# A change to a kernel

A Trainium2 kernel in Tile for eight cores. Each change is traced through the code before it is run; then its result is given, and at the end why.

## The inputs

From the reference program:

~~~python
D_MODEL = 1024
BATCH = 1
SEQ = 1024
DEPTH = 1
CHUNK = 64
N_META = 16
EPS = 1e-6
ATT_HEADS = 8
ATT_KV_HEADS = 2
ATT_HEAD_DIM = 64
WINDOW = 128
WINDOW_CHUNKS = WINDOW // CHUNK
GLA_HEADS = 4
GLA_DK = 64
GLA_DV = 128
GLA_GATE_RANK = 16
GLA_GATE_TEMP = 16.0
D_FF = 2816
ATT_Q = ATT_HEADS * ATT_HEAD_DIM
ATT_KV = ATT_KV_HEADS * ATT_HEAD_DIM
GLA_QK = GLA_HEADS * GLA_DK
GLA_V = GLA_HEADS * GLA_DV
SPLITS = (ATT_Q, ATT_KV, ATT_KV, GLA_QK, GLA_QK, GLA_V, GLA_V, GLA_GATE_RANK, D_MODEL, D_MODEL)
D_IN = ATT_Q + 2 * ATT_KV + 2 * GLA_QK + 2 * GLA_V + GLA_GATE_RANK + 2 * D_MODEL
kernel_name = "hybrid_swa_sink_alibi_gla_macaron_meta"
_drawn_inputs = setup_float32
def setup_float32(seed: int = 0) -> dict:
    key = jax.random.key(0)
    ks = jax.random.split(key, 24)
    f32 = jnp.float32
    def nrm(k, shape, scale):
        return jax.random.normal(k, shape, f32) * scale
    def gain(k, shape):
        return 1.0 + 0.02 * jax.random.normal(k, shape, f32)
    return {
        "x": nrm(ks[0], (BATCH, SEQ, D_MODEL), 1.0),
        "meta_tokens": nrm(ks[1], (N_META, D_MODEL), 1.0),
        "ffn1_norm": gain(ks[2], (DEPTH, D_MODEL)),
        "ffn1_w_gate": nrm(ks[3], (DEPTH, D_MODEL, D_FF), D_MODEL ** -0.5),
        "ffn1_w_up": nrm(ks[4], (DEPTH, D_MODEL, D_FF), D_MODEL ** -0.5),
        "ffn1_w_down": nrm(ks[5], (DEPTH, D_FF, D_MODEL), D_FF ** -0.5),
        "mix_norm": gain(ks[6], (DEPTH, D_MODEL)),
        "w_in": nrm(ks[7], (DEPTH, D_MODEL, D_IN), D_MODEL ** -0.5),
        "gla_gate_w": nrm(ks[8], (DEPTH, GLA_GATE_RANK, GLA_QK), GLA_GATE_RANK ** -0.5),
        "gla_gate_b": nrm(ks[9], (DEPTH, GLA_QK), 0.1),
        "gla_out_norm": gain(ks[10], (DEPTH, GLA_DV)),
        "att_sinks": nrm(ks[11], (DEPTH, ATT_HEADS), 1.0),
        "w_branch_att": nrm(ks[12], (DEPTH, ATT_Q, D_MODEL), ATT_Q ** -0.5),
        "w_branch_gla": nrm(ks[13], (DEPTH, GLA_V, D_MODEL), GLA_V ** -0.5),
        "w_out": nrm(ks[14], (DEPTH, D_MODEL, D_MODEL), D_MODEL ** -0.5),
        "ffn2_norm": gain(ks[15], (DEPTH, D_MODEL)),
        "ffn2_w_gate": nrm(ks[16], (DEPTH, D_MODEL, D_FF), D_MODEL ** -0.5),
        "ffn2_w_up": nrm(ks[17], (DEPTH, D_MODEL, D_FF), D_MODEL ** -0.5),
        "ffn2_w_down": nrm(ks[18], (DEPTH, D_FF, D_MODEL), D_FF ** -0.5),
        "final_norm": gain(ks[19], (D_MODEL,)),
    }
def setup_float32(seed=0):
    import zlib
    import numpy as np
    out = dict(_drawn_inputs(seed))
    spreads = {}
    factors = {'ffn1_norm': 5.711,
     'mix_norm': 4.098,
     'gla_gate_b': 3.993,
     'gla_out_norm': 8.0,
     'att_sinks': 64.0,
     'ffn2_norm': 20.742,
     'final_norm': 8.045}
    for name, (base, spread) in spreads.items():
        noise = np.random.default_rng([zlib.crc32(name.encode()), seed]).standard_normal(out[name].shape)
        drawn = base * np.exp(spread * noise) if base else spread * noise
        out[name] = __import__('jax').numpy.asarray(drawn.astype(out[name].dtype))
    for name, factor in factors.items():
        out[name] = (out[name] * factor).astype(out[name].dtype)
    return out
def setup_inputs():
    return {k: jnp.asarray(v).astype(jnp.bfloat16) for k, v in setup_float32(0).items()}
~~~

## The kernel

This version passes the check below. Parts that the changes do not touch are left out, as marked.

~~~python
import numpy as np
from concourse import bass, mybir
from concourse.libnrt import (
    PhysicalAddress,
    get_dma_mask_from_physical,
    logical_to_physical_core_id,
)
F32 = mybir.dt.float32
BF16 = mybir.dt.bfloat16
F32R = mybir.dt.float32r
AF = mybir.ActivationFunctionType
ALU = mybir.AluOpType
ET = mybir.EngineType
EPS = 1e-6
NEG = -1.0e30
DEPTH = 3
def input_shard_spec():
    return {
        "x": (None, ("core_a", "core_b"), None),
        "meta_tokens": (("core_a", "core_b"), None),
        "ffn1_w_gate": (None, None, "hbm"),
        "ffn1_w_up": (None, None, "hbm"),
        "ffn1_w_down": (None, "hbm", None),
        "ffn2_w_gate": (None, None, "hbm"),
        "ffn2_w_up": (None, None, "hbm"),
        "ffn2_w_down": (None, "hbm", None),
    }
def _target(arm, rank):
    lg = arm.logical - arm.logical % 8 + rank
    ph = logical_to_physical_core_id(lg, arm.node_id_4, trn_type="TRN2")
    pa = PhysicalAddress.from_phys(ph)
    return pa, get_dma_mask_from_physical(arm.pa.phys, ph)
def _mask_between(arm, src, dst):
    base = arm.logical - arm.logical % 8
    s = logical_to_physical_core_id(base + src, arm.node_id_4, trn_type="TRN2")
    d = logical_to_physical_core_id(base + dst, arm.node_id_4, trn_type="TRN2")
    return get_dma_mask_from_physical(s, d)
def _bits(mask):
    return bin(mask).count("1")
def kernel(tc, ins, outs):
    nc = tc.nc
    out = outs[0]
    PE, ACT, DVE, POOL, SP = nc.tensor, nc.scalar, nc.vector, nc.gpsimd, nc.sync
# ... lines 44 to 58 left out
    for r in range(8):
        rk[r, :, 0] = NEG if r == 0 else 0.0
        rk[r, :, 1:8] = (np.arange(7) < r).astype(np.float32)[None, :]
        rk[r, :, 24 + r % 2] = 1.0
# ... lines 63 to 67 left out
    with pool_w as W, pool_a as A, pool_p as P, tc.manual_schedule():
        def sb(shape, dt, tag, bufs=1):
            return A.tile(shape, dt, tag=tag, name=tag, bufs=bufs)
        def ps():
            return P.tile([128, 512], F32, tag="mm", name="mm", bufs=6)
        def pt():
            return P.tile([128, 8, 128], BF16, tag="tr", name="tr", bufs=2)
        bulk = []
        def after(inst, other):
            tc.add_manual_dep(
                inst, other.name,
                mybir.DependencyInfo(mybir.DependencyClass.Sync, mybir.DependencyReason.DATA), reason="pace the weight stream",
            )
        marks = {}
        def wload(dst, src, depth=DEPTH):
            d = SP.dma_start(out=dst, in_=src)
            if len(bulk) >= depth:
                after(d.ins, bulk[-depth])
            bulk.append(d.ins)
        x = ins["x"]
        wg = W.tile([128, 8, 1408], BF16, tag="wg", name="wg1")
        wu = W.tile([128, 8, 1408], BF16, tag="wu", name="wu1")
        wd = W.tile([128, 11, 1024], BF16, tag="wd", name="wd1")
        def wview(n):
            return tuple(ins[f"ffn{n}_w_{w}"][0].rearrange("(k p) n -> p k n", p=128) for w in ("gate", "up", "down"))
# ... lines 93 to 101 left out
        ACT.preload_act_table_set("silu_and_others")
        SP.dma_start(out=identt[:], in_=id_d[:, :])
        SP.dma_start(out=xin[:, 1, :], in_=x[0, 128:256, :])
        POOL.dma_start(out=g1row[:], in_=ins["ffn1_norm"][0].rearrange("(k p) -> k p", p=128))
        POOL.dma_start(out=metai[:], in_=ins["meta_tokens"][:, :])
        for w_, d_ in ((wg, g_d), (wu, u_d)):
            for k in (0, 4):
                SP.dma_start(out=w_[:, k : k + 4, 0:256], in_=d_[:, k : k + 4, 0:256])
        pid_s = SP.partition_id()
        SP.dma_start(out=rkt[:], in_=rk_d[bass.ds(pid_s, 1), :, :].rearrange("o p f -> (o p) f"))
        pid_v = DVE.partition_id()
        own_c = bass.ds((pid_v % 2) * 128, 128)
# ... lines 114 to 122 left out
        def wt(shape, tag, name):
            return W.tile(shape, BF16, tag=tag, name=name)
        sect = ((1792, 2320), (512, 1280), (1280, 1792), (0, 512), (2320, 3344), (3344, 4368))
        wis = [wt([128, 8, b - a], "wi%d" % i, "wi%d" % i) for i, (a, b) in enumerate(sect)]
        def wi(k, c0, c1):
            for t, (a, b) in zip(wis, sect):
                if a <= c0 and c1 <= b:
                    return t[:, k, c0 - a : c1 - a]
            raise ValueError((c0, c1))
# ... lines 132 to 134 left out
        for a, b in ((0, 3), (3, 6), (6, 9), (9, 11)):
            wload(wd[:, a:b, :], d_d[:, a:b, :])
        SP.dma_start(out=cstt[:], in_=cst_d[:, :])
        gatew = sb([17, 256], BF16, "gatew")
        SP.dma_start(out=gatew[0:16, :], in_=ins["gla_gate_w"][0])
        SP.dma_start(out=gatew[16:17, :], in_=ins["gla_gate_b"][:, :])
        sinkt = sb([128, 8], BF16, "sinkt")
        SP.dma_start(out=sinkt[:], in_=ins["att_sinks"][0].partition_broadcast(128))
        goutt = sb([128, 128], BF16, "goutt")
        SP.dma_start(out=goutt[:], in_=ins["gla_out_norm"][0].partition_broadcast(128))
        gft = sb([128, 512], BF16, "gft")
        gft4 = sb([128, 256], BF16, "gft4")
# ... lines 147 to 159 left out
        def extra(t, a, k):
            return t[:, 8192 + a : 8192 + a + k * 128].rearrange("p (k n) -> p k n", k=k)
# ... lines 162 to 192 left out
        for c in range(4):
            SP.dma_start(out=gft4[c * 32 : c * 32 + 32, :], in_=ins["final_norm"][c * 256 : c * 256 + 256].partition_broadcast(32))
        for c in range(2):
            SP.dma_start(out=gft[c * 64 : c * 64 + 64, :], in_=ins["final_norm"][c * 512 : c * 512 + 512].partition_broadcast(64))
        rcv1 = sb([128, 8, 128], BF16, "rcv1")
        evm = sb([128, 8, 32], BF16, "evm")
# ... lines 199 to 202 left out
        rb2 = sb([128, 2, 128], F32, "rb2")
        cc_guard = tc.collective(
            replica_groups=[list(range(8))],
            shared_outs=[rcv1[:], evm[:], kvp[:], every[:], xg2[:], rb2[:]],
            sems=8,
        )
        with cc_guard as cc:
            sem = list(cc.sems)
            def pair_send(pieces, wait=True):
                for arm in tc.SwitchCoreId([ET.Pool], n=256):
                    me = arm.logical % 8
                    pa, mask_ = _target(arm, me ^ 1)
                    for dst, src, s in pieces:
                        cc.remote_dma(dst, src, remote_sem=s, pid=pa.pnc, routing_id=pa.rid, dma_engine_mask=mask_)
                for dst, src, s in pieces if wait else ():
                    cc.wait_inc(s, 16, acquire=[dst])
            def ring_send(dst, src, s):
                for arm in tc.SwitchCoreId([ET.Pool], n=256):
                    me = arm.logical % 8
                    pa, mask_ = _target(arm, (me + 1) % 8)
                    cc.remote_dma(dst, src, remote_sem=s, pid=pa.pnc, routing_id=pa.rid, dma_engine_mask=mask_)
                    cc.wait_inc(s, _bits(_mask_between(arm, (me + 7) % 8, me)), acquire=[dst])
            ones_b = sb([128, 128], BF16, "ones_b")
            POOL.memset(ones_b[:], 1.0)
# ... lines 227 to 232 left out
            def powrs(dst, src, n, width):
                t = sb(list(src.shape), F32, "powt", bufs=2)
                POOL.tensor_scalar(out=t[:], in0=src, scalar1=1.0 / n, scalar2=EPS, op0=ALU.mult, op1=ALU.add)
                POOL.tensor_tensor(out=dst, in0=t[:], in1=mhalf[0 : src.shape[0], 0:width], op=ALU.pow)
# ... lines 237 to 239 left out
            def bcast(dst, col, n):
                dg = sb([128, 128], F32R, "diag", bufs=2) if n == 128 else sb([16, 16], F32R, "diagm")
                DVE.tensor_scalar(out=dg[0:n, 0:n], in0=ident[0:n, 0:n], scalar1=col, scalar2=None, op0=ALU.mult)
                PE.matmul(dst, ones_f[0:n, :], dg[0:n, 0:n], start=True, stop=True)
# ... lines 244 to 247 left out
            def bc(col, n):
                return col.unsqueeze(2).to_broadcast([128, 4, n])
            def ptm(name):
                return P.tile([128, 8, 128], BF16, tag="mm", name=name, bufs=6)
# ... lines 252 to 256 left out
            for t, a in ((0, 0), (0, 1), (1, 0), (2, 0), (1, 1)):
                for i in range(4 if t < 2 else 8):
                    k = a * 4 + i
                    if t == 2:
                        PE.transpose(pxm[:, k // 2, k % 2 * 4 : k % 2 * 4 + 4], metai[:, k * 128 : (k + 1) * 128], ident[0:4, 0:4])
                    else:
                        PE.transpose(px[t][a][:, i, :], xin[:, t, k * 128 : (k + 1) * 128], ident)
            pxmv = pxm[:, 0:4, 0:8].rearrange("p a (b n) -> p a b n", b=2)
            gmv = gcol[:, 0:8].rearrange("p (a b) -> p a b", b=2).unsqueeze(3).to_broadcast([128, 4, 2, 4])
            xgm = xg[:, :, 256:260].rearrange("p (a b) n -> p a b n", b=2)
            def xg_out(t, a):
                ks = slice(a * 4, a * 4 + 4)
                DVE.tensor_tensor(out=xg[:, ks, t * 128 : t * 128 + 128], in0=px[t][a][:, 0:4], in1=bc(gcol[:, ks], 128), op=ALU.mult)
# ... lines 270 to 283 left out
            def h1_part(t, a):
                ks = slice(a * 4, a * 4 + 4)
                if t == 1:
                    DVE.tensor_scalar(out=h1[:, ks, 0:128], in0=px[1][a][:, 0:4], scalar1=rkt[:, 25:26], scalar2=None, op0=ALU.mult)
                else:
                    DVE.scalar_tensor_tensor(
                        out=h1[:, ks, 0:128], in0=px[0][a][:, 0:4], scalar=rkt[:, 24:25], in1=h1[:, ks, 0:128], op0=ALU.mult, op1=ALU.add,
                    )
# ... lines 292 to 294 left out
            def ffn_mm(p, wgu, i, f, rhs_of, c0, c1):
                for k in range(8):
                    PE.matmul(p[:, c0:c1], wgu(i, k, f), rhs_of(k), start=(k == 0), stop=(k == 7))
            def ffn_act(pg, pu, n, r, hdst):
                tg = sb([128, 272], F32, "sc", bufs=3)
                DVE.tensor_tensor(out=tg[:, 0:n], in0=pg[:, 0:n], in1=r, op=ALU.mult)
                sg = sb([128, 272], BF16, "sg", bufs=2)
                ACT.activation(out=sg[:, 0:n], in_=tg[:, 0:n], func=AF.Silu)
                su = sb([128, 272], BF16, "su", bufs=2)
                DVE.scalar_tensor_tensor(out=su[:, 0:n], in0=pu[:, 0:n], scalar=0.5, in1=r, op0=ALU.mult, op1=ALU.mult)
                for dst, c in hdst:
                    DVE.tensor_tensor(out=dst, in0=su[:, c], in1=sg[:, c], op=ALU.mult)
            def h_dst(f):
                return [(hT[:, f, 0:128], own_c), (hT[:, f, 128:256], par_c), (hT[:, f, 256:260], slice(256, 260))]
            w1 = lambda i, k, f: (wg, wu)[i][:, k, f * 128 : (f + 1) * 128]
            first = []
            for f in range(11):
                pg, pu = ps(), ps()
                ffn_mm(pg, w1, 0, f, lambda k: xg[:, k, :], 0, 260)
                ffn_mm(pu, w1, 1, f, lambda k: xg[:, k, :], 0, 260)
                if f == 0:
                    first = [(pg, pu)]
# ... lines 317 to 344 left out
            def down_mm(m, fs):
                for f in fs:
                    PE.matmul(pd[m][:, 0:132], wd[:, f, m * 128 : (m + 1) * 128], hT[:, f, 128:260], start=(f == 0), stop=(f == 10))
            for m in range(8):
# ... lines 349 to 352 left out
                elif m > 1:
                    pd.append(ps())
                down_mm(m, range(10 if m < 2 else 0, 11))
                p_ = pd[m]
                gate_i = ACT.activation(out=snd1[:, m, :], in_=p_[:, 0:128], func=AF.Copy)
                add_i = DVE.tensor_tensor(out=sndm[:, m, :], in0=p_[:, 128:132], in1=h1[:, m, 128:132], op=ALU.add)
                DVE.scalar_tensor_tensor(out=bias[:, m, :], in0=dist_t, scalar=-(2.0 ** -(m + 1)), in1=msk[:], op0=ALU.mult, op1=ALU.add)
                if m == 3:
                    pair_send([(rcv1[:, 0:4, :], snd1[:, 0:4, :], sem[0])])
            pair_send([(rcv1[:, 4:8, :], snd1[:, 4:8, :], sem[1])], False)
            cc.remote_dma_broadcast_einops(evm[:], sndm[:].rearrange("p k i -> p (k i)"), remote_sem=sem[7], repeat="R p f -> S p R f")
            cc.wait_inc(sem[1], 16, acquire=[rcv1[:, 4:8, :]])
            u = sb([128, 8, 144], BF16, "u")
            sq = sb([128, 8, 144], BF16, "sq")
            after(bulk[marks["wi2"]], add_i.ins)
            DVE.tensor_tensor(out=h1[:, 0:4, 0:128], in0=h1[:, 0:4, 0:128], in1=rcv1[:, 0:4, :], op=ALU.add)
            POOL.tensor_tensor(out=h1[:, 4:8, 0:128], in0=h1[:, 4:8, 0:128], in1=rcv1[:, 4:8, :], op=ALU.add)
            cc.wait_inc(sem[7], 16, acquire=[evm[:]])
            evmv = evm[:].rearrange("p (r s) (k i) -> p s k r i", s=2, k=8)
            POOL.tensor_tensor(out=h1[:, :, 128:144].rearrange("p k (r i) -> p k r i", i=4), in0=evmv[:, 0], in1=evmv[:, 1], op=ALU.add)
            def u_out(m):
                DVE.tensor_scalar(out=u[:, m, 0:128], in0=h1[:, m, 0:128], scalar1=gcol[:, 8 + m : 9 + m], scalar2=None, op0=ALU.mult)
# ... lines 375 to 388 left out
            def pst():
                return P.tile([128, 512], F32, tag="tr", name="trf", bufs=2)
            def sumsq(sq, n):
                p_ = pst()
                for k in range(8):
                    PE.matmul(p_[:, 0:1], sq[:, k, 0:128], ones_b[:, 0:1], start=(k == 0), stop=(k == 7))
                if n > 128:
                    for k in range(8):
                        PE.matmul(p_[0 : n - 128, 1:2], sq[:, k, 128:n], ones_b[:, 0:1], start=(k == 0), stop=(k == 7))
                return p_
            def rstd_cols(p_, n):
                w = 2 if n > 128 else 1
                c = sb([128, 2], F32, "ncol", bufs=2)
                POOL.memset(c[:], 1.0)
                DVE.tensor_copy(out=c[:, 0:1], in_=p_[:, 0:1])
                if n > 128:
                    DVE.tensor_copy(out=c[0 : n - 128, 1:2], in_=p_[0 : n - 128, 1:2])
                powrs(c[:, 0:w], c[:, 0:w], 1024, w)
                return c
            def rstd_rows(c, n):
                p_ = pst()
                bcast(p_[:, 0:128], c[:, 0:1], 128)
                if n > 128:
                    bcast(p_[:, 128:n], c[0 : n - 128, 1:2], n - 128)
                return p_
            def proj_fm(dst, cols, n0, n1):
                for k in range(8):
                    PE.matmul(dst, cols(k), u[:, k, n0:n1], start=(k == 0), stop=(k == 7))
            def proj_tm(dst, c0, c1, t0, t1):
                for k in range(8):
                    PE.matmul(dst, u[:, k, t0:t1], wi(k, c0, c1), start=(k == 0), stop=(k == 7))
            def wcols(c0, c1):
                return lambda k: wi(k, c0, c1)
            pga = ps()
            proj_tm(pga[:, 144:272], 640, 768, 0, 128)
# ... lines 424 to 437 left out
            def rbx(k, n=128):
                return rb[:, 0:n].unsqueeze(1).to_broadcast([128, k, n])
            paq = [ps(), ps()]
            def aq_mm(i):
                for j in range(2):
                    proj_fm(paq[i][:, j * 128 : j * 128 + 128], wcols(i * 256 + j * 128, i * 256 + j * 128 + 128), 0, 128)
# ... lines 444 to 449 left out
            after(bulk[marks["wi5"]], gate_i.ins)
            ring_send(kvp[:], kvo[:], sem[5])
            pz = ps()
            pzv = pz[:, 0:288].rearrange("p (b n) -> p b n", b=2)
# ... lines 454 to 458 left out
            def aq_out(i):
                DVE.scalar_tensor_tensor(
                    out=aq[:, 2 * i : 2 * i + 2, :], in0=paq[i][:, 0:256].rearrange("p (a n) -> p a n", a=2), scalar=0.125, in1=rbx(2),
                    op0=ALU.mult, op1=ALU.mult,
                )
# ... lines 464 to 500 left out
            def kcat_own(g):
                for t in range(2):
                    DVE.tensor_tensor(
                        out=kcat[t * 64 : t * 64 + 64, g, 128:272], in0=pk[g * 64 : g * 64 + 64, 0:144],
                        in1=rb[g * 64 : g * 64 + 64, :], op=ALU.mult,
                    )
# ... lines 507 to 515 left out
            def gq_mm(b):
                proj_fm(pgq[:, b * 128 : (b + 1) * 128], wcols(768 + b * 128, 896 + b * 128), 0, 128)
# ... lines 518 to 551 left out
            def score_mm(h, alloc=ps):
                rows = slice((h % 2) * 64, (h % 2) * 64 + 64)
                p_ = alloc()
                PE.matmul(p_[:, 0:272], aq[rows, h // 2, :], kcat[rows, h // 4, :], start=True, stop=True)
                return p_
            def score_out(h, p_):
                sc = sb([128, 272], F32, "sc", bufs=3)
                DVE.tensor_tensor_reduce(
                    out=sc[:], in0=p_[:, 0:272], in1=bias[:, h, :], scale=-1.0, scalar=nsink[:, h : h + 1],
                    op0=ALU.add, op1=ALU.min, accum_out=nmx[:, h : h + 1],
                )
                ACT.activation(out=pb[:, h, :], in_=sc[:], func=AF.Exp, scale=-1.0, bias=nmx[:, h : h + 1], accum_out=sm_[:, h : h + 1])
# ... lines 564 to 592 left out
            POOL.memset(ball[:], 0.0)
            cc.remote_dma_broadcast_einops(every[:], mine[:], remote_sem=sem[2], repeat="R p f -> S p R f")
            cc.wait_inc(sem[2], 16, acquire=[every[:]])
            after(bulk[marks["wb"] + 1], gate_i.ins)
            ps2, ps3 = score_mm(2, pst), score_mm(3, pst)
# ... lines 598 to 600 left out
            def gr_mm(ks):
                for k in ks:
                    PE.matmul(pgr[:], u[:, k, 0:128], wi(k, 1792, 2304), start=(k == 0), stop=(k == 7), skip_group_check=True)
            gr_mm(range(4))
            ps4, ps5 = score_mm(4, lambda: p45[0]), score_mm(5, lambda: p45[1])
            for h, p_ in ((2, ps2), (3, ps3), (4, ps4), (5, ps5)):
                score_out(h, p_)
# ... lines 608 to 622 left out
            def att_out(par):
                DVE.tensor_tensor(
                    out=att.rearrange("p (b t) n -> p t b n", t=2)[:, par], in0=pat[par][:, 0:256].rearrange("p (b n) -> p b n", b=2),
                    in1=caus_t.unsqueeze(1).to_broadcast([128, 2, 128]), op=ALU.mult,
                )
# ... lines 628 to 641 left out
            for h in range(8):
                if h in (5, 7):
                    ACT.activation(out=pb[:, h, :], in_=pb[:, h, :], func=AF.Copy, scale=rsm[:, h : h + 1])
                else:
                    DVE.tensor_scalar(out=pb[:, h, :], in0=pb[:, h, :], scalar1=rsm[:, h : h + 1], scalar2=None, op0=ALU.mult)
            ACT.activation(out=tgr[:], in_=pgr[:], func=AF.Tanh, scale=rch[:])
            def gates_mm(q4, p_=None, blocks=range(4)):
                p_ = p_ or ps()
                for i in blocks:
                    c0 = 2320 + (q4 * 4 + i) * 128
                    proj_fm(p_[:, i * 128 : (i + 1) * 128], wcols(c0, c0 + 128), 0, 128)
                return p_
            def gates_out(q4, p_):
                gz = sb([128, 4, 128], BF16, "sc", bufs=3)
                DVE.tensor_tensor(out=gz[:], in0=p_[:].rearrange("p (a n) -> p a n", a=4), in1=rbx(4), op=ALU.mult)
                def tanh():
                    ACT.activation(out=gts[:, q4 * 4 : q4 * 4 + 4, :], in_=gz[:], func=AF.Tanh, scale=0.5)
                return tanh
            pg0 = gates_mm(0)
            pg1 = gates_mm(1)
            DVE.tensor_tensor(out=wgt[:, :, 1:8], in0=wgt[:, :, 1:8], in1=wmask, op=ALU.mult)
            DVE.scalar_tensor_tensor(out=sgr[:], in0=tgr[:], scalar=1.0, in1=pgr[:], op0=ALU.add, op1=ALU.mult)
            S = sm
            spt = sb([128, 2, 128], F32, "sq")
            Sp, St = spt[:, 0, :], spt[:, 1, :]
            NP = 3
            mc = sb([128, 8, 16], BF16, "um")
            POOL.tensor_copy(out=mc[:], in_=pb[:, :, 256:272])
            def e_(j, b):
                return every[:, j, b * 128 : (b + 1) * 128]
            def w_(j, b):
                return wgt[:, b, j + 1 : j + 2]
            for j in range(NP):
                POOL.tensor_scalar(out=St if j else Sp, in0=e_(j, 1), scalar1=w_(j, 1), scalar2=None, op0=ALU.mult)
                if j:
                    POOL.tensor_tensor(out=Sp, in0=Sp, in1=St, op=ALU.add)
            for b in range(2):
                for h in range(2):
                    rows = slice(h * 64, h * 64 + 64)
                    r = 4 * b + 2 * h
                    DVE.tensor_scalar(
                        out=S[rows, b, :].rearrange("p (a v) -> p a v", a=2), in0=every[rows, r : r + 2, 260:324],
                        scalar1=wgt[rows, b, 0:1], scalar2=None, op0=ALU.mult,
                    )
            for j in range(7):
                for b in range(2):
                    if b == 0 or j >= NP:
                        DVE.scalar_tensor_tensor(out=S[:, b, :], in0=e_(j, b), scalar=w_(j, b), in1=S[:, b, :], op0=ALU.mult, op1=ALU.add)
            DVE.tensor_tensor(out=S[:, 1, :], in0=S[:, 1, :], in1=Sp, op=ALU.add)
            for b in range(2):
                DVE.scalar_tensor_tensor(
                    out=sst[:, 1, b, :], in0=S[:, b, :], scalar=eb[:, b, 63:64], in1=kv0[:, b, :], op0=ALU.mult, op1=ALU.add,
                )
            pTm = sb([128, 128], BF16, "pTm")
            pTp = [pt(), pt()]
            for s in range(2):
                for h in range(8):
                    PE.transpose(pTp[s][:, h, :], pb[:, h, s * 128 : (s + 1) * 128], ident)
            ACT.activation(out=pT[:, 0], in_=pTp[0][:], func=AF.Copy)
            ACT.activation(out=pT[:, 1], in_=pTp[1][:], func=AF.Copy)
            pg2 = gates_mm(2)
            pmt = pt()
            PE.transpose(pmt[:, 0, :], mc[:].rearrange("p h m -> p (h m)"), ident)
            ACT.activation(out=pTm[:], in_=pmt[:, 0, :], func=AF.Copy)
            po = pst()
            for g in range(2):
                hs = slice(4 * g, 4 * g + 4)
                o_ = po[g * 64 : g * 64 + 64, :]
                PE.matmul(o_, kvp[:, 128 + g * 64 : 192 + g * 64], pT[:, 0, hs, :].rearrange("p h n -> p (h n)"), start=True, stop=False, skip_group_check=True)
                PE.matmul(o_, kvo[:, 128 + g * 64 : 192 + g * 64], pT[:, 1, hs, :].rearrange("p h n -> p (h n)"), start=False, stop=False, skip_group_check=True)
                for j in range(4):
                    PE.matmul(o_[:, j * 128 : (j + 1) * 128], mavm[:, g * 4 + j, :], pTm[:], start=False, stop=(j == 3), skip_group_check=True)
            ACT.activation(out=ya.rearrange("p j n -> p (j n)"), in_=po[:], func=AF.Copy)
            tanh0 = gates_out(0, pg0)
            ACT.activation(out=sst[:, 0], in_=S[:], func=AF.Copy)
            tanh1 = gates_out(1, pg1)
            pg3 = gates_mm(3, None, (0, 1))
            POOL.tensor_tensor(
                out=sgr[:].rearrange("p (h v) -> p h v", h=4), in0=sgr[:].rearrange("p (h v) -> p h v", h=4),
                in1=gch[:].unsqueeze(1).to_broadcast([128, 4, 128]), op=ALU.mult,
            )
            h1g = sb([128, 8, 128], F32, "t4")
            POOL.tensor_tensor(out=h1g[:], in0=h1[:, :, 0:128], in1=gcol[:, 16:24].unsqueeze(2).to_broadcast([128, 8, 128]), op=ALU.mult)
            mixed = sb([128, 8, 128], BF16, "t10")
            def branch(w, y, half, g0, dst):
                p_ = ps()
                for i in range(4):
                    m = half * 4 + i
                    for k in range(4):
                        PE.matmul(p_[:, i * 128 : (i + 1) * 128], w[:, k, m * 128 : (m + 1) * 128], y[:, k, :], start=(k == 0), stop=(k == 3))
                def out_():
                    g_ = gts[:, g0 + half * 4 : g0 + half * 4 + 4, :].rearrange("p a n -> p (a n)")
                    DVE.scalar_tensor_tensor(out=dst, in0=g_, scalar=1.0, in1=p_[:], op0=ALU.add, op1=ALU.mult)
                return out_
            bra = [sb([128, 512], BF16, "kcat"), sb([128, 512], BF16, "t1")]
            gss = sb([128, 4], F32, "gss")
            grs = sb([128, 4], F32, "grs")
            pos = [ps(), ps()]
            for c in range(2):
                for b in range(2):
                    for h in range(2):
                        rows = slice(h * 64, h * 64 + 64)
                        PE.matmul(
                            pos[h][c * 64 : (c + 1) * 64, b * 128 : (b + 1) * 128], qe[rows, b, c * 64 : (c + 1) * 64], sst[rows, c, b, :],
                            start=(b == 0), stop=False, skip_group_check=True,
                        )
            for h in range(2):
                for b in range(2):
                    PE.matmul(
                        pos[h][:, b * 128 : (b + 1) * 128], att[:, 2 * b + h, :], gv[:, (2 * b + h) * 128 : (2 * b + h + 1) * 128],
                        start=False, stop=True, skip_group_check=True,
                    )
            for h in range(2):
                for b in range(2):
                    junk2 = sb([128, 128], BF16, "su", bufs=2)
                    ACT.activation(out=junk2[:], in_=pos[h][:, b * 128 : (b + 1) * 128], func=AF.Square, accum_out=gss[:, 2 * b + h : 2 * b + h + 1])
            powrs(grs[:], gss[:], 128, 4)
            for h in range(4):
                DVE.tensor_tensor(
                    out=og[:, h, :], in0=pos[h % 2][:, (h // 2) * 128 : (h // 2 + 1) * 128], in1=sgr[:, h * 128 : (h + 1) * 128], op=ALU.mult,
                )
            tanh0()
            tanh2 = gates_out(2, pg2)
            br0 = branch(wba, ya, 0, 0, bra[0][:])
            br1 = branch(wba, ya, 1, 0, bra[1][:])
            dgo = sb([128, 4, 128], BF16, "az")
            for h in range(4):
                if h % 2:
                    ACT.activation(out=dgo[:, h, :], in_=ident, func=AF.Copy, scale=grs[:, h : h + 1])
                else:
                    DVE.tensor_scalar(out=dgo[:, h, :], in0=ident, scalar1=grs[:, h : h + 1], scalar2=None, op0=ALU.mult)
            tanh1()
            br0()
            gates_mm(3, pg3, (2,))
            pog = [pst(), pst()]
            for h in range(4):
                PE.matmul(pog[h // 2][:, h % 2 * 128 : h % 2 * 128 + 128], og[:, h, :], dgo[:, h, :], start=True, stop=True)
            gates_mm(3, pg3, (3,))
            DVE.tensor_copy(out=yb[:, 0:2], in_=pog[0][:, 0:256].rearrange("p (h n) -> p h n", h=2))
            ACT.activation(out=yb[:, 2:4], in_=pog[1][:, 0:256].rearrange("p (h n) -> p h n", h=2), func=AF.Copy)
            br1()
            tanh2()
            gates_out(3, pg3)()
            pB = [ps(), ps()]
            def branch_b(half):
                for i in range(4):
                    m = half * 4 + i
                    for k in range(4):
                        PE.matmul(pB[half][:, i * 128 : (i + 1) * 128], wbg[:, k, m * 128 : (m + 1) * 128], yb[:, k, :], start=(k == 0), stop=(k == 3))
            def mix(qr):
                t2 = sb([128, 256], BF16, "sg", bufs=2)
                g_ = gts[:, 8 + qr * 2 : 10 + qr * 2, :].rearrange("p a n -> p (a n)")
                cs = slice(qr % 2 * 256, qr % 2 * 256 + 256)
                DVE.scalar_tensor_tensor(out=t2[:], in0=g_, scalar=1.0, in1=pB[qr // 2][:, cs], op0=ALU.add, op1=ALU.mult)
                DVE.tensor_tensor(out=mixed[:, qr * 2 : qr * 2 + 2, :].rearrange("p a n -> p (a n)"), in0=bra[qr // 2][:, cs], in1=t2[:], op=ALU.add)
            branch_b(0)
            branch_b(1)
            for qr in range(4):
                mix(qr)
            h2b = sb([128, 8, 128], BF16, "t8")
            sq2 = sb([128, 8, 144], BF16, "sq")
            pw = [ps() for i in range(4)] + [pst() for i in range(2)]
            def wo_mm(m, ks):
                for k in ks:
                    PE.matmul(pw[m][:, 0:128], wo[:, k, m * 128 : (m + 1) * 128], mixed[:, k, :], start=(k == 0), stop=(k == 7))
            def h2_out(m):
                g_ = DVE.scalar_tensor_tensor(out=h2b[:, m, :], in0=pw[m][:, 0:128], scalar=0.5, in1=h1[:, m, 0:128], op0=ALU.mult, op1=ALU.add)
                ACT.activation(out=sq2[:, m, 0:128], in_=h2b[:, m, :], func=AF.Square)
                return g_
            for ks in (range(2), range(2, 4)):
                for m in range(6):
                    wo_mm(m, ks)
            for m in range(8):
                if m >= 6:
                    pw.append(ps())
                wo_mm(m, range(4, 8) if m < 6 else range(8))
                gate_i = DVE.scalar_tensor_tensor(out=xg2[:, 0, m, :], in0=pw[m][:, 0:128], scalar=hgc[:, m : m + 1], in1=h1g[:, m, :], op0=ALU.mult, op1=ALU.add)
                if m == 5:
                    h2_out(0)
                    h2_out(1)
            after(bulk[marks["w2_3"] + 1], gate_i.ins)
            pair_send([(xg2[:, 1, a : a + 4, :], xg2[:, 0, a : a + 4, :], sem[3 + a // 4]) for a in (0, 4)])
            for m in range(2, 8):
                h2_out(m)
            ACT.preload_act_table_set("silu_and_others")
            wf2 = lambda i, k, f: w2[f][0][:, k, i, w2[f][1] * 128 : (w2[f][1] + 1) * 128]
            own = lambda k: xg2[:, 0, k, :]
            par_ = lambda k: xg2[:, 1, k, :]
            both = lambda k: xg2[:, :, k, :]
            first = []
            def f2_mm(f, rhs_of, c0, splits=(range(8),), parts=(0, 1)):
                for ks in splits:
                    for i, p_ in [(i, first[f][i]) for i in parts]:
                        for k in ks:
                            PE.matmul(p_[:, c0 : c0 + 128], wf2(i, k, f), rhs_of(k), start=(k == 0), stop=(k == 7))
            for f in range(3):
                first.append((ps(), ps()))
                f2_mm(f, own, 0, (range(7), range(7, 8)) if f == 0 else (range(8),))
                if f == 1:
                    c2 = rstd_cols(sumsq(sq2, 128), 128)
            f2_mm(0, par_, 128, parts=(0,))
            f2_mm(0, par_, 128, (range(3),), parts=(1,))
            p_ = rstd_rows(c2, 128)
            f2_mm(0, par_, 128, (range(3, 8),), parts=(1,))
            gate_i = DVE.tensor_copy(out=rb2[:, 0, :], in_=p_[:, 0:128])
            after(bulk[marks["w2_5"]], gate_i.ins)
            pair_send([(rb2[:, 1, :], rb2[:, 0, :], sem[6])])
        rcv2 = W.tile([128, 1024], BF16, tag="wi0", name="rcv2")
        fin = W.tile([128, 8, 1024], BF16, tag="wi5", name="fin")
        POOL.memset(fin[:, 1:8, :], 0.0)
        fsrc = sb([128, 1024], BF16, "t9")
        with tc.collective(replica_groups=[list(range(8))], shared_outs=[rcv2[:], fin[:]], sems=8) as cc:
            sem = list(cc.sems)
            hT2 = sb([128, 11, 256], BF16, "hT")
            rb2v = rb2[:].rearrange("p a n -> p (a n)")
            for f in range(11):
                if f < 3:
                    pg, pu = first[f]
                    if f > 0:
                        f2_mm(f, par_, 128)
                else:
                    pg, pu = ps(), ps()
                    ffn_mm(pg, wf2, 0, f, both, 0, 256)
                    ffn_mm(pu, wf2, 1, f, both, 0, 256)
                ffn_act(pg, pu, 256, rb2v, [(hT2[:, f, :], slice(0, 256))])
            fold = sb([128, 128], F32, "ones_f")
            POOL.tensor_tensor(
                out=fold[:].rearrange("p (a n) -> p a n", a=2), in0=ident[:, 0:64].unsqueeze(1).to_broadcast([128, 2, 64]),
                in1=ident[:, 64:128].unsqueeze(1).to_broadcast([128, 2, 64]), op=ALU.add,
            )
            fold4 = sb([128, 128], F32, "diag", bufs=2)
            POOL.tensor_tensor(
                out=fold4[:].rearrange("p (a n) -> p a n", a=4), in0=fold[:, 0:32].unsqueeze(1).to_broadcast([128, 4, 32]),
                in1=fold[:, 32:64].unsqueeze(1).to_broadcast([128, 4, 32]), op=ALU.add,
            )
            groups = ((0, 64, 0), (64, 32, 512), (96, 32, 768))
            def down2(base, g, last, mid=None, at=0):
                t0, nt, o = groups[g]
                w = nt * 8
                p_ = ps()
                for f in range(11):
                    if mid and f == at:
                        mid()
                    for c in range(128 // nt):
                        PE.matmul(
                            p_[c * nt : c * nt + nt, 0:w], hT2[:, f, base + t0 : base + t0 + nt], wd2[:, f, c * w : c * w + w],
                            start=(f == 0), stop=(last and f == 10), skip_group_check=True,
                        )
                return p_
            snd2 = sb([128, 1024], BF16, "t10")
            def send(g, mid=None, at=0):
                t0, nt, o = groups[g]
                p_ = down2(128, g, True, mid, at)
                cs = slice(o, o + nt * 8)
                ACT.activation(out=snd2[:, cs], in_=p_[:, 0 : nt * 8], func=AF.Copy)
                return (rcv2[:, cs], snd2[:, cs], sem[g])
            pair_send([send(0), send(1)])
            ACT.preload_act_table_set("natural_log_exp_and_others")
            yg = sb([128, 1024], F32, "t4")
            yss = sb([128, 3], F32, "yss")
            yrs = sb([128, 3], F32, "yrs")
            junk3 = sb([128, 512], BF16, "zb")
            def own_group(g, mid=None, at=0):
                t0, nt, o = groups[g]
                w = nt * 8
                p_ = down2(0, g, False, mid, at)
                for k in range(nt // 16):
                    for c in range(128 // nt):
                        PE.matmul(
                            p_[c * nt : c * nt + nt, k * 128 : k * 128 + 128], h2b[:, c * (nt // 16) + k, t0 : t0 + nt], ident,
                            start=False, stop=False, skip_group_check=True,
                        )
                PE.matmul(p_[:, 0:w], ident, rcv2[:, o : o + w], start=False, stop=True, skip_group_check=True)
                ACT.activation(out=junk3[:, 0:w], in_=p_[:, 0:w], func=AF.Square, accum_out=yss[:, g : g + 1])
                DVE.tensor_tensor(out=yg[:, o : o + w], in0=p_[:, 0:w], in1=gft[:] if nt == 64 else gft4[:], op=ALU.mult)
            def norm(g):
                t0, nt, o = groups[g]
                w = nt * 8
                pf = pst()
                PE.matmul(pf[:, 0:1], (fold if nt == 64 else fold4)[:], yss[:, g : g + 1], start=True, stop=True)
                r = yrs[:, g : g + 1]
                ACT.activation(out=r, in_=pf[:, 0:1], func=AF.Ln, scale=1.0 / 1024, bias=eps1[:])
                ACT.activation(out=r, in_=r, func=AF.Exp, scale=-0.5)
                for a in range(o, o + w, 256):
                    lo, hi = slice(a, a + 96), slice(a + 96, a + 256)
                    ACT.activation(out=fsrc[:, lo], in_=yg[:, lo], func=AF.Copy, scale=r)
                    n_ = DVE.tensor_scalar(out=fsrc[:, hi], in0=yg[:, hi], scalar1=r, scalar2=None, op0=ALU.mult)
                return n_
            def arrivals(arm):
                return sum(_bits(_mask_between(arm, r_, 0)) for r_ in range(1, 8))
            def gather_first(piece):
                dst, src, s_ = piece
                pieces = ((0, 256, sem[3]), (256, 512, sem[6]))
                for arm in tc.SwitchCoreId([ET.Pool], n=256):
                    me = arm.logical % 8
                    if me != 0:
                        pa, mask_ = _target(arm, 0)
                        for a, b, s in pieces:
                            cc.remote_dma(fin[:, me, a:b], fsrc[:, a:b], remote_sem=s, local_sem=sem[7], pid=pa.pnc, routing_id=pa.rid, dma_engine_mask=mask_)
                    pa, mask_ = _target(arm, me ^ 1)
                    cc.remote_dma(dst, src, remote_sem=s_, pid=pa.pnc, routing_id=pa.rid, dma_engine_mask=mask_)
                    cc.wait_inc(s_, 16, acquire=[dst])
                    if me == 0:
                        for a, b, s in pieces:
                            cc.wait_inc(s, arrivals(arm), acquire=[fin[:, 1:8, a:b]])
                    else:
                        cc.wait_inc(sem[7], 2 * _bits(_mask_between(arm, me, 0)), acquire_for_writing=[fsrc[:, 0:512]])
            def gather(g):
                t0, nt, o = groups[g]
                a, b, s = o, o + nt * 8, sem[3 + g]
                for arm in tc.SwitchCoreId([ET.Pool], n=256):
                    me = arm.logical % 8
                    if me == 0:
                        cc.wait_inc(s, arrivals(arm), acquire=[fin[:, 1:8, a:b]])
                    else:
                        pa, mask_ = _target(arm, 0)
                        cc.remote_dma(fin[:, me, a:b], fsrc[:, a:b], remote_sem=s, local_sem=sem[7] if g == 1 else None, pid=pa.pnc, routing_id=pa.rid, dma_engine_mask=mask_)
                        if g == 2:
                            cc.wait_inc(sem[7], _bits(mask_), acquire_for_writing=[fsrc[:, 512:768]], block_collective=True)
            def store_own(eng, g):
                t0, nt, o = groups[g]
                n = 128 // nt
                eng.dma_start(out=out[0, t0 : t0 + nt, :].rearrange("t (c d) -> c t d", c=n), in_=fsrc[:, o : o + nt * 8])
            def store(eng, g, c, a, b):
                t0, nt, o = groups[g]
                cols = slice(c * nt * 8 + a - o, c * nt * 8 + b - o)
                o_ = out[0, 128:1024, cols].rearrange("(r t) d -> t r d", t=128)[t0 : t0 + nt]
                return eng.dma_start(out=o_, in_=fin[c * nt : c * nt + nt, 1:8, a:b])
            own_group(0)
            piece = send(2, lambda: norm(0), 9)
            gather_first(piece)
            own_group(1)
            own_group(2, lambda: norm(1), 8)
            gather(1)
            norm_i = norm(2)
            with tc.If(pid_s == 0):
                store_own(SP, 0)
                for a in (0, 256):
                    for c in range(2):
                        store(SP, 0, c, a, a + 256)
                for c in range(4):
                    store(SP, 1, c, 512, 768)
            gather(2)
            store_own(POOL, 1)
            store_own(POOL, 2)
            for c in range(4):
                store((SP, ACT)[c % 2], 2, c, 768, 1024)
~~~

## The check

Each version is built for the chip and then run in the instruction-level simulator with its race detector on. The run must end, and the outputs must be finite and agree with the reference within bounds. A version can fail by a data race, a semaphore race, a deadlock, NaN or inf, wrong values, a read of memory that it has not written, or a refusal by the build. The simulator fills memory that was never written with NaN and refuses most reads of bytes that still belong to an earlier tile. Tile gives a tile its slot at its first write; tiles of one tag take their slots in the order in which the code first writes them, while other ready work may be reordered; a deadlock over slots is found when the kernel is built. The race detector takes semaphore waits and drains, with what follows from them, as order. Queue order serves between TensorE's matmuls and transposes, except in the row-tile case below; on another engine it does not order a compute instruction's write after an earlier compute instruction's read, whatever the distance. It also counts as data races, when nothing orders them, two engines on one PSUM bank and 32-partition quadrant, reads included; two matmuls from different row tiles of one tiling mode into one bank and quadrant; and two Pool instructions in which different Q7 cores both read or both write the same 16 partitions, the cores being counted from each operand's start partition. A wait on an engine's compute instruction covers its earlier compute instructions. Most reads of SBUF or PSUM bytes last written under another tensor's name are refused, padding included.

## Change 1, to the kernel above

~~~diff
--- before.py
+++ after.py
@@ -849,8 +849,9 @@
         rcv2 = W.tile([128, 1024], BF16, tag="wi0", name="rcv2")
         fin = W.tile([128, 8, 1024], BF16, tag="wi5", name="fin")
         POOL.memset(fin[:, 1:8, :], 0.0)
+        fin_d = nc.dram_tensor("fin_d", [8, 32, 1024], BF16)
         fsrc = sb([128, 1024], BF16, "t9")
-        with tc.collective(replica_groups=[list(range(8))], shared_outs=[rcv2[:], fin[:]], sems=8) as cc:
+        with tc.collective(replica_groups=[list(range(8))], shared_outs=[rcv2[:], fin[:], fin_d[:, :, :]], sems=8) as cc:
             sem = list(cc.sems)
             hT2 = sb([128, 11, 256], BF16, "hT")
             rb2v = rb2[:].rearrange("p a n -> p (a n)")
@@ -949,13 +950,14 @@
             def gather(g):
                 t0, nt, o = groups[g]
                 a, b, s = o, o + nt * 8, sem[3 + g]
+                into = lambda r: fin_d[r].rearrange("t (c d) -> c t d", c=4) if g == 2 else fin[:, r, a:b]
                 for arm in tc.SwitchCoreId([ET.Pool], n=256):
                     me = arm.logical % 8
                     if me == 0:
-                        cc.wait_inc(s, arrivals(arm), acquire=[fin[:, 1:8, a:b]])
+                        cc.wait_inc(s, arrivals(arm), acquire=[fin_d[1:8, :, :] if g == 2 else fin[:, 1:8, a:b]])
                     else:
                         pa, mask_ = _target(arm, 0)
-                        cc.remote_dma(fin[:, me, a:b], fsrc[:, a:b], remote_sem=s, local_sem=sem[7] if g == 1 else None, pid=pa.pnc, routing_id=pa.rid, dma_engine_mask=mask_)
+                        cc.remote_dma(into(me), fsrc[:, a:b], remote_sem=s, local_sem=sem[7] if g == 1 else None, pid=pa.pnc, routing_id=pa.rid, dma_engine_mask=mask_)
                         if g == 2:
                             cc.wait_inc(sem[7], _bits(mask_), acquire_for_writing=[fsrc[:, 512:768]], block_collective=True)
             def store_own(eng, g):
@@ -984,5 +986,4 @@
             gather(2)
             store_own(POOL, 1)
             store_own(POOL, 2)
-            for c in range(4):
-                store((SP, ACT)[c % 2], 2, c, 768, 1024)
+            SP.dma_start(out=out[0, 128:1024, :].rearrange("(r t) d -> r t d", t=128)[:, 96:128, :], in_=fin_d[1:8, :, :])
~~~

### Trace

1. The hunks in order:
 - `fin_d = nc.dram_tensor("fin_d", [8, 32, 1024], BF16)`: a new DRAM buffer, outside every pool, with no tag.
 - `shared_outs` of the second collective gains `fin_d[:, :, :]`; `sems=8` stays.
 - `gather(g)`: a lambda `into` sends group 2 to `fin_d` and group 1 to `fin`. The acquire for group 2 becomes `fin_d[1:8, :, :]`. `sem[5]` and `sem[7]` keep their counts.
 - The four `store(..., 2, c, 768, 1024)` on SP and ACT become one SP DMA from `fin_d[1:8, :, :]`.

2. Shapes of the send. `groups[2] = (96, 32, 768)`, so a=768, b=1024. `fin_d[r]` is [32, 1024]; with c=4 the view is [4, 32, 256], or 32768 elements. The source `fsrc[:, 768:1024]` is [128, 256], also 32768. Source partition p = c*32 + t meets element (c, t). `store_own` pairs the same two ranks in a plain `dma_start`, with n=4. Whether `remote_dma` takes the different ranks is decided by no printed line. The order of elements agrees.

3. Is the destination legal? The Trainium skill's hang page counts a remote DMA into HBM among remote writes, so HBM can be a target. Each row run is 256*2 = 512 bytes, and the t step is 1024 elements. No element is named twice, and senders me=1..7 fill disjoint 64 KiB slabs.

4. Semaphores. Core 0 waits `cc.wait_inc(s, arrivals(arm), ...)`, with s = `sem[5]` for g=2 and arrivals summed over senders 1 to 7. Each sender still issues one remote DMA on `sem[5]` with the same `mask_`. The destination's slowest dim is now 4; could fewer engines count? The DMA page says k is limited by the slowest dims, but also that SWDGE posts from all 16 for an ordinary DMA; `remote_dma` with a mask is not described there. The kernel's wait uses only mask bits. No printed line ties that count to the view, so no finding.

5. Local wait. For g=1 `local_sem=sem[7]`; for g=2 the sender waits `_bits(mask_)` on `sem[7]` with `block_collective=True`. Neither line changed its count. The source range `fsrc[:, 512:768]` belongs to group 1 and is not rewritten afterwards.

6. Core 0's final read. After `gather(2)`, rank 0 has acquired `fin_d[1:8, :, :]`, and SP reads exactly that range. Output view: r=7, t rows 96:128, d=1024; source is [7, 32, 1024]. For r=1 the output rows are 128+96 to 128+127, core 1's last group. For r index 6, rows are 896+96 to 896+127, core 7's last group. Columns c*256+d agree with step 2. Rank 0 gets right values.

7. Which cores run that SP line? `with tc.If(pid_s == 0):` encloses only `store_own(SP, 0)` and the stores of groups 0 and 1. `gather(2)`, `store_own(POOL, 1)`, `store_own(POOL, 2)` and the new DMA are dedented, so all eight cores execute it.

8. Who writes `fin_d` on core 3? A sender uses `_target(arm, 0)`, so its `into(3)` write lands on core 0. No core targets rank 1 to 7 with `fin_d`. The printed kernel has no local DMA or memset into `fin_d`. In the old code the matching read of `fin[:, 1:8, 768:1024]` on cores 1 to 7 was covered by `POOL.memset(fin[:, 1:8, :], 0.0)`. That memset stays with `fin` and does not touch the new tensor.

9. Does declaration in `shared_outs` or the acquire make it defined? On ranks 1 to 7 the `me == 0` arm is not taken, so no acquire of `fin_d` occurs there. Listing it as shared writes no bytes. Thus 7*32*1024 elements of never-written DRAM are read on each of cores 1 to 7, whatever the schedule.

10. Would it matter that the bytes go only to a non-zero core's `out`? Groups 0 and 1 of remote rows are stored only where `pid_s == 0`, so those cores' outputs are already incomplete and are evidently not the compared result. The read itself remains a read of unwritten memory, which the check names. If the read were tolerated, NaN would only enter outputs that appear unused.

11. Remaining places: removal of the ACT stores leaves no dependent wait, and the If block's stores concern columns 0:768 of `fin`, disjoint from the new path.

12. Weighing: rank 0's data path traces through. The unconditional SP read on cores 1 to 7 has no writer on any schedule and is the strongest fault. Acceptance of a DRAM destination of unlike rank by the builder is a smaller doubt. The forecast is a refused read of never-written memory.

Verdict before the run: it reads memory that it has not written, or goes out of bounds (chance of passing: 23 in 100).

### Result

The version produced NaN or inf.

~~~text
concourse.bass_interp.WorkerFailure: Worker process crashed during simulation: 2 (exit code 1), 6 (exit code 1)
Worker 2 raised bass_rust.NonfiniteError: fin_d has 229376 nan elements, 100%
(The other workers' errors are in this exception's `raised`, and on stderr.)
~~~

## Trying a fix

Steps 8 and 9 found this fault. Worker 2 reports 229376 NaN elements in `fin_d`, which is 7*32*1024, the whole source `fin_d[1:8, :, :]` of the new SP DMA. The repair must keep that read on core 0, where the senders write.

~~~diff
--- before.py
+++ after.py
@@ -987,3 +987,4 @@
             store_own(POOL, 1)
             store_own(POOL, 2)
-            SP.dma_start(out=out[0, 128:1024, :].rearrange("(r t) d -> r t d", t=128)[:, 96:128, :], in_=fin_d[1:8, :, :])
+            with tc.If(pid_s == 0):
+                SP.dma_start(out=out[0, 128:1024, :].rearrange("(r t) d -> r t d", t=128)[:, 96:128, :], in_=fin_d[1:8, :, :])
~~~

Cores 1 to 7 now skip the read, as they already skip the remote rows of groups 0 and 1. On core 0 the DMA follows the join of `gather(2)` and still waits for the count announced on `sem[5]`. A second `If` on `pid_s` is a form the kernel already uses. The remaining risk is a fault on core 0 that the crash hid, such as the completion count of the four-row view; that weighs less than the match with existing code. Chance of passing: 84 in 100.

The patched version passed the check.

The run confirms that guarding the SP read cures the fault; the patched version was not run on a chip. The change is kept whole, DRAM buffer and single store included. What it gives up is that cores 1 to 7 no longer write the group 2 remote rows of their own `out`. The completion count of the four-row view, named as a risk in the forecast, raised no error in this run.

## Why change 1 failed

The check fills memory that was never written with NaN, and neither `shared_outs` nor an acquire writes a byte, so a buffer is defined only on the cores where some instruction or a peer's send writes it.

The old stores were equally unguarded, but `POOL.memset(fin[:, 1:8, :], 0.0)` had given `fin` zeros on every core.

On a chip only the checker objects: those cores would copy stale DRAM into rows of their own `out`, where the guarded stores already leave the remote rows of groups 0 and 1 unstored, and core 0's rows would still be right.

The trace in hindsight. The forecast was right in its cause, and steps 7 to 9 decided it. The verdict's label, a read of memory that it has not written, and step 12's "refused read of never-written memory" differ from the result: the run gave a `NonfiniteError` on NaN. The result settles that the build accepted a DRAM destination view with more dimensions than its source, the doubt in steps 2 and 12. The count of step 4 is supported by the patched version, which keeps that send. Step 10's "appear unused" rests on which outputs are compared, which is not printed.

To carry over. When a receive buffer is replaced by a new one, list its writers on every core, including any memset that covered the old one, and check that each core which runs the read has such a writer.
